# A change to a kernel

A Trainium2 kernel in Tile for eight cores. Each change is traced through the code before it is run; then its result is given, and at the end why.

## The inputs

From the reference program:

~~~python
D_MODEL = 2048
BATCH = 1
SEQ = 256
DEPTH = 2
GRID_W = 64
CTX_LEN = 256
HEAD_DIM = 128
H_A = 4
WIN_H = 8
WIN_W = 16
H_B = 8
KV_B = 2
H_C = 4
DC = HEAD_DIM // 2
Q_BLOCK = 128
ROPE_THETA = 10000.0
EPS = 1e-6
A_W = H_A * HEAD_DIM
B_QW = H_B * HEAD_DIM
B_KW = KV_B * HEAD_DIM
C_W = H_C * HEAD_DIM
GATE_W = 3 * D_MODEL
SPLITS = (A_W, A_W, A_W, A_W, B_QW, B_KW, B_KW, B_QW, C_W, C_W, C_W, C_W, GATE_W)
N_IN = sum(SPLITS)
kernel_name = "hybrid_natten_gqa_diffattn_prefix_dit"
_drawn_inputs = setup_float32
def setup_float32(seed: int = 0) -> dict:
    key = jax.random.key(0)
    ks = jax.random.split(key, 24)
    f32 = jnp.float32
    sd = D_MODEL ** -0.5
    def nrm(k, shape, s):
        return jax.random.normal(k, shape, f32) * s
    return {
        "x": nrm(ks[0], (BATCH, SEQ, D_MODEL), 1.0),
        "c": nrm(ks[1], (BATCH, D_MODEL), 1.0),
        "ctx": nrm(ks[2], (BATCH, CTX_LEN, D_MODEL), 1.0),
        "c_ctx": nrm(ks[3], (D_MODEL,), 1.0),
        "norm_w": 1.0 + nrm(ks[4], (DEPTH, D_MODEL), 0.02),
        "w_ada": nrm(ks[5], (DEPTH, D_MODEL, 3 * D_MODEL), 0.5 * sd),
        "b_ada": nrm(ks[6], (DEPTH, 3 * D_MODEL), 0.01),
        "w_in": nrm(ks[7], (DEPTH, D_MODEL, N_IN), sd),
        "b_gate": nrm(ks[8], (DEPTH, GATE_W), 0.01),
        "rpb": nrm(ks[9], (DEPTH, H_A, 2 * WIN_H - 1, 2 * WIN_W - 1), 0.02),
        "q_norm_w": 1.0 + nrm(ks[10], (DEPTH, HEAD_DIM), 0.02),
        "k_norm_w": 1.0 + nrm(ks[11], (DEPTH, HEAD_DIM), 0.02),
        "lam_q1": nrm(ks[12], (DEPTH, DC), 0.1),
        "lam_k1": nrm(ks[13], (DEPTH, DC), 0.1),
        "lam_q2": nrm(ks[14], (DEPTH, DC), 0.1),
        "lam_k2": nrm(ks[15], (DEPTH, DC), 0.1),
        "subln_w": 1.0 + nrm(ks[16], (DEPTH, HEAD_DIM), 0.02),
        "w_bo_a": nrm(ks[17], (DEPTH, A_W, D_MODEL), A_W ** -0.5),
        "w_bo_b": nrm(ks[18], (DEPTH, B_QW, D_MODEL), B_QW ** -0.5),
        "w_bo_c": nrm(ks[19], (DEPTH, C_W, D_MODEL), C_W ** -0.5),
        "w_out": nrm(ks[20], (DEPTH, D_MODEL, D_MODEL), sd),
        "final_norm_w": 1.0 + nrm(ks[21], (D_MODEL,), 0.02),
    }
def setup_float32(seed=0):
    import zlib
    import numpy as np
    out = dict(_drawn_inputs(seed))
    spreads = {}
    factors = {'norm_w': 8.0,
     'b_ada': 8.0,
     'b_gate': 8.0,
     'rpb': 8.0,
     'q_norm_w': 8.0,
     'k_norm_w': 8.0,
     'lam_q1': 7.184,
     'lam_k1': 5.605,
     'lam_q2': 6.353,
     'lam_k2': 8.0,
     'subln_w': 8.0,
     'final_norm_w': 2.763}
    for name, (base, spread) in spreads.items():
        noise = np.random.default_rng([zlib.crc32(name.encode()), seed]).standard_normal(out[name].shape)
        drawn = base * np.exp(spread * noise) if base else spread * noise
        out[name] = __import__('jax').numpy.asarray(drawn.astype(out[name].dtype))
    for name, factor in factors.items():
        out[name] = (out[name] * factor).astype(out[name].dtype)
    return out
def setup_inputs():
    return {k: jnp.asarray(v).astype(jnp.bfloat16) for k, v in setup_float32(0).items()}
~~~

## The kernel

This version passes the check below. Parts that the changes do not touch are left out, as marked.

~~~python
import math
import numpy as np
import concourse.bass as bass
import concourse.tile as tile
from concourse import mybir
BF = mybir.dt.bfloat16
F16 = mybir.dt.float16
F32 = mybir.dt.float32
I32 = mybir.dt.int32
AF = mybir.ActivationFunctionType
OP = mybir.AluOpType
AX = mybir.AxisListType
GROUP = [list(range(8))]
EPS = 1e-6
# ... lines 15 to 58 left out
def _body(tc, ins, outs, es):
# ... lines 60 to 62 left out
    V, S, G, T, SP = nc.vector, nc.scalar, nc.gpsimd, nc.tensor, nc.sync
    pid = SP.partition_id()
    grp = SP.snap(pid // 4)
# ... lines 66 to 71 left out
    wp = es.enter_context(tc.sbuf_pool(name="wp", bufs=1))
    ap_ = es.enter_context(tc.sbuf_pool(name="act", bufs=1))
    tp = es.enter_context(tc.sbuf_pool(name="tmp", bufs=2))
# ... lines 75 to 77 left out
    def acc(n=512):
        return pacc.tile([128, n], F32, tag="acc", name="acc")
    def ptile(dt=F32, n=512):
        return ptr.tile([128, n], dt, tag="tr", name="tr")
    def after(inst, dep, why):
        tc.add_manual_dep(inst.ins, dep.ins.name, mybir.DependencyInfo(
            mybir.DependencyClass.Sync, mybir.DependencyReason.DATA), reason=why)
    chain = []
    IN_FLIGHT = 3.4
    def wdma(dst, src, paced=True, dep=None):
        n = 1
        for d in src.shape:
            n *= d
        cost = max(0.36, n * 2 / 333e3 * (2 if src.shape[-1] < 256 else 1))
        i = SP.dma_start(out=dst, in_=src)
        if dep is not None:
            after(i, dep, "order")
        if paced:
            tot = 0.0
            for prev, c in reversed(chain):
                if tot >= IN_FLIGHT:
                    after(i, prev, "pace")
                    break
                tot += c
        chain.append((i, cost))
        return i
# ... lines 104 to 109 left out
    G.affine_select(out=ident, in_=ident, pattern=[[1, 128]], compare_op=OP.is_equal, fill=0.0, base=0, channel_multiplier=-1)
# ... lines 111 to 116 left out
    def load_ada(l, parts, paced, first=False):
        src = w_ada[l].rearrange("(k p) n -> p k n", p=128)
        for j in parts:
            for h in range(2):
                t = (wp.tile([128, 8, 256], BF, name="ada", tag="wg%d_%d" % (j, h)) if first
                     else ap_.tile([128, 8, 256], BF, name="ada", tag="adas%d" % h))
                wdma(t[:], src[:, 8 * h:8 * h + 8, bass.ds(pid * 256 + 2048 * j, 256)], paced)
                ada_w[l, j, h] = t
    xT = ap_.tile([128, 2, 512], F32, name="xT")
# ... lines 126 to 144 left out
    def rsqrt(dst, v, n, between=None):
        yi = tp.tile([128, n], I32, tag="rsq_i%d" % n, name="yi")
        y = tp.tile([128, n], F32, tag="rsq_y%d" % n, name="y")
        t = tp.tile([128, n], F32, tag="rsq_t%d" % n, name="t")
        V.tensor_scalar(yi[:], v.bitcast(I32), 1, None, op0=OP.logical_shift_right)
        V.tensor_scalar(y[:].bitcast(I32), yi[:], -1.0, float(0x5F1FFFF9), op0=OP.mult, op1=OP.add)
        c0 = 0.703952253
        for it, (a, b) in enumerate(((-c0, c0 * 2.38924456), (-0.5, 1.5))):
            V.tensor_tensor(t[:], y[:], y[:], op=OP.mult)
            if between:
                between()
            V.scalar_tensor_tensor(t[:], t[:], a, v, op0=OP.mult, op1=OP.mult)
            if between:
                between()
            V.scalar_tensor_tensor(dst if it else y[:], t[:], b, y[:], op0=OP.add, op1=OP.mult)
    def allgather(dst, src, *, pattern="R p f -> S p R f"):
        with tc.collective(replica_groups=GROUP, shared_outs=[dst], sems=1) as cc:
            (recv,) = cc.sems
            inc = cc.remote_dma_broadcast_einops(dst, src, remote_sem=recv, repeat=pattern)
            cc.wait_inc(recv, inc, acquire=[dst])
    def interleave(filler, steps, ratio=1.0):
        due = 0.0
        for _ in steps:
# ... lines 168 to 171 left out
    def drain_gen(g):
        for _ in g:
            pass
# ... lines 175 to 183 left out
    for i in range(2):
        cs = csilu[:, 16 * i:16 * i + 16]
# ... lines 186 to 188 left out
    def ada_cols(l, js):
        for j in js:
            pt = ptile(F32, 16)
            for b in range(2):
                for k in range(16):
                    T.matmul(pt[:, 4 * b:4 * b + 4], ada_w[l, j, k // 8][:, k % 8, b * 128:(b + 1) * 128], cvec[:, k, :],
                             start=k == 0, stop=k == 15)
            o = cp.tile([128, 2, 2], F32, name="ada_%d_%d" % (l, j))
            V.tensor_reduce(o[:], pt[:, 0:8].rearrange("p (b i h) -> p b i h", b=2, i=2), axis=AX.X, op=OP.add)
            bia = vec1[:, 0:28].rearrange("p (b n) -> p b n", b=2)[:, :, 3 * l + j:3 * l + j + 1].to_broadcast([128, 2, 2])
            V.tensor_tensor(o[:], o[:], bia, op=OP.add)
            ada_out[l, j] = o
            yield
    def amul(dst, l):
        nw = vec1[:, 0:28].rearrange("p (b n) -> p b n", b=2)[:, :, 12 + l:13 + l].to_broadcast([128, 2, 2])
        return V.scalar_tensor_tensor(dst.rearrange("p (b i) -> p b i", b=2), ada_out[l, 1][:], 1.0, nw,
                                      op0=OP.add, op1=OP.mult)
# ... lines 206 to 208 left out
    rb0 = [ap_.tile([128, 256], F32, name="rb0_%d" % i, tag="sz%d" % i) for i in range(2)]
    def bcast_cols(cols):
        n = cols.shape[1]
        ps = ptile(F32, 256)
        for i in range(n):
            dgt = tp.tile([128, 128], F32, tag="dgt", name="dgt", bufs=4)
            V.tensor_scalar(dgt[:], ident, cols[:, i:i + 1], None, op0=OP.mult)
            T.matmul(ps[:, i * 128:(i + 1) * 128], ones_f[:], dgt[:], start=True, stop=True)
        return ps
    def own_T():
        for b in range(2):
            pt = ptile(BF, 512)
            for t in range(4):
                T.transpose(pt[:, t * 128:(t + 1) * 128], xown[:, t, b * 128:(b + 1) * 128], identb[:])
            V.tensor_copy(xT[:, b, :], pt[:])
    own_T()
    for t in range(4):
        jk = tp.tile([128, 256], BF, tag="w1k", name="jk", bufs=4)
        S.activation(jk[:], xown[:, t, :], AF.Square, accum_out=ss0[:, t:t + 1])
    allgather(sall0[:], ss0[:])
    tot0 = tp.tile([128, 4], F32, tag="tot", name="tot0")
    V.tensor_reduce(tot0[:], sall0[:].rearrange("p r f -> p f r"), axis=AX.X, op=OP.add)
    V.tensor_scalar(tot0[:], tot0[:], 1.0 / 2048, EPS, op0=OP.mult, op1=OP.add)
    rsqrt(rstd0[:], tot0[:], 4)
    def row0(s):
        V.tensor_copy(rb0[s][:], bcast_cols(rstd0[:, 2 * s:2 * s + 2])[:, 0:256])
    row0(0)
    p1 = ptile(BF, 32)
    for b in range(2):
        T.transpose(p1[:, 14 * b:14 * b + 14], rows1[:, 128 * b:128 * b + 128], identb[0:14, 0:14])
    T.transpose(p1[:, 28:30], rows2[:], identb[0:2, 0:2])
    vec1 = cp.tile([128, 30], F32, name="vec1")
    V.tensor_copy(vec1[:], p1[:, 0:30])
    bgh = cp.tile([128, 2, 6], F32, name="bgh")
    V.tensor_scalar(bgh[:], vec1[:, 0:28].rearrange("p (b n) -> p b n", b=2)[:, :, 6:12], 0.5, None, op0=OP.mult)
    drain_gen(ada_cols(0, (1, 0)))
    a0 = cp.tile([128, 4], F32, name="a0")
    c_done = amul(a0[:], 0)
    w_qkv, w_z, w_g, w_bo, w_o = {}, {}, {}, {}, {}
    NCH = [(0, 2), (2, 4), (4, 6), (6, 10), (10, 13), (13, 16)]
    chunk_of = {k: i for i, (a, b) in enumerate(NCH) for k in range(a, b)}
# ... lines 250 to 265 stand in the diff
            w_z[h] = wp.tile([128, 8, 256], BF, name="wz", tag="wz%d" % h)
            for i, o in enumerate([pid * 128 + grp * 4096 + 1536, 3584 + pid * 128]):
                wdma(w_z[h][:, :, i * 128:(i + 1) * 128], src[:, 8 * h:8 * h + 8, bass.ds(o, 128)])
    def load_g(l, js, dep=None):
        src = w_in[l].rearrange("(k p) n -> p k n", p=128)
        for j in js:
            for h in range(2):
                w_g[j, h] = wp.tile([128, 8, 256], BF, name="wg", tag="wg%d_%d" % (j, h))
                wdma(w_g[j, h][:], src[:, 8 * h:8 * h + 8, bass.ds(6656 + 2048 * j + pid * 256, 256)], dep=dep)
    def load_o(l):
        col = bass.ds(pid * 256, 256)
        def kp(n):
            return ins[n][l].rearrange("(k p) n -> p k n", p=128)[:, :, col]
        for h in range(2):
            w_bo[h] = wp.tile([128, 8, 256], BF, name="wbo", tag="wbo%d" % h)
            w_o[h] = wp.tile([128, 8, 256], BF, name="wo", tag="wo%d" % h)
        wdma(w_bo[0][:, 0:4, :], kp("w_bo_a"))
        wdma(w_bo[0][:, 4:8, :], kp("w_bo_c"))
# ... lines 284 to 301 stand in the diff
        for b in range(2):
            last = V.scalar_tensor_tensor(hown[s][:, 1, b, :], t32[b][:], sh[b], hown[s][:, 0, b, :],
                                          op0=OP.add, op1=OP.subtract)
        hh, hl = (h[s][:].rearrange("p (r b) t -> p r b t", b=2) for h in (h_hi, h_lo))
        mv = [(hh[:, :, b, :], hown[s][:, 0, b, :]) for b in range(2)]
        mv.append((hl.rearrange("p r b t -> p r (b t)"), hown[s][:, 1].rearrange("p b t -> p (b t)")))
        with tc.collective(replica_groups=GROUP, shared_outs=[h_hi[s][:], h_lo[s][:]], sems=3) as cc:
            inc = [cc.remote_dma_broadcast_einops(d, x, remote_sem=cc.sems[i], repeat="R p f -> S p R f")
                   for i, (d, x) in enumerate(mv)]
            for i, (d, x) in enumerate(mv):
                cc.wait_inc(cc.sems[i], inc[i], acquire=[d])
        return last
    lo_done = own_h(0)
    row0(1)
    load_qkv(0, (3,), dep=lo_done, parts=QK)
    load_qkv(0, (4, 5), parts=QK)
    scl = cp.tile([128, 8], F32, name="scl")
    wdma(scl[:], d_sc[bass.ds(pid, 1), :, :].rearrange("o p n -> (o p) n"))
    m1, m2, f_c, f_a = (scl[:, i:i + 1] for i in range(4))
    qkw = cp.tile([128, 2, 2, 128], BF, name="qkw")
    for i, n in enumerate(("q_norm_w", "k_norm_w")):
        wdma(qkw[:, i], ins[n].rearrange("l d -> (l d)").unsqueeze(0).to_broadcast([128, 256]).rearrange("p (l d) -> p l d", l=2))
    lamt = cp.tile([128, 4, 2, 64], BF, name="lamt")
    for i, n in enumerate(("lam_q1", "lam_k1", "lam_q2", "lam_k2")):
# ... lines 326 to 386 stand in the diff
                if not isk:
                    S.copy(qT[:, h, 0, :], pt[:])
                    if hl:
                        V.tensor_tensor(qT[:, h, 1, :], pt[:], qT[:, h, 0, :], op=OP.subtract)
                else:
                    lst = [(0, m1), (1, m2)] if h == 0 else [(2, 128 ** -0.5)]
                    for i, sc in lst:
                        d = kT[:, i, 0, ko:ko + 256]
                        S.activation(d, pt[:], AF.Copy, scale=sc)
                        if hl:
                            V.scalar_tensor_tensor(kT[:, i, 1, ko:ko + 256], pt[:], sc, d, op0=OP.mult, op1=OP.subtract)
                yield
    def scores(l, s, qt, m, qT, kT, nk):
# ... lines 400 to 403 left out
        for i, (a, b) in enumerate(terms):
            T.matmul(ps[:, 0:nk], qT[:, h, a, qt * 128:(qt + 1) * 128], kT[:, m, b, 0:nk],
                     start=i == 0, stop=(i == len(terms) - 1) and not bia)
        if bia:
            T.matmul(ps[:, 256:512], identb[:], bias[l][:, qt, :], start=False, stop=True)
        return ps
    def softmax(ps, nk, tag):
        mx = tp.tile([128, 1], F32, tag="mx", name="mx", bufs=6)
        V.tensor_reduce(mx[:], ps[:, 0:nk], axis=AX.X, op=OP.max, negate=True)
        pe = tp.tile([128, 512], F16, tag="pe" + tag, name="pe")
        sm = tp.tile([128, 1], F32, tag="sm", name="sm", bufs=6)
        S.activation(pe[:, 0:nk], ps[:, 0:nk], AF.Exp, bias=mx[:], accum_out=sm[:])
        return pe, sm
    def recip(sm):
        r = tp.tile([128, 1], F32, tag="rs", name="rs", bufs=6)
        V.reciprocal(r[:], sm[:])
        return r
    def transpose_p(pn, nk, eng):
        pt = ptile(F16, 512)
        for j in range(nk // 128):
            T.transpose(pt[:, j * 128:(j + 1) * 128], pn[:, j * 128:(j + 1) * 128], identh[:])
        o = tp.tile([128, 512], F16, tag="pT", name="pT", bufs=3)
        if eng is S:
            S.copy(o[:, 0:nk], pt[:, 0:nk])
# ... lines 428 to 430 left out
    def attend(l, s, qt, qT, kT, vt, szt, omine, os=None):
# ... lines 432 to 440 left out
        rl = tp.tile([128, 1], F32, tag="rl", name="rl")
        V.tensor_tensor(rl[:], r2[:], neglam[l][:], op=OP.mult)
        V.tensor_scalar(pe2[:, 0:nk], pe2[:, 0:nk], rl[:], None, op0=OP.mult)
        pa = tp.tile([128, 512], F16, tag="pa", name="pa")
        V.scalar_tensor_tensor(pa[:, 0:nk], pe1[:, 0:nk], r1[:], pe2[:, 0:nk], op0=OP.mult, op1=OP.add)
# ... lines 446 to 456 left out
        jk = tp.tile([128, 128], BF, tag="sqj", name="sqj")
# ... lines 458 to 469 left out
        on = tp.tile([128, 128], F16, tag="on", name="on")
# ... lines 471 to 476 left out
        T.transpose(pt[:], on[:], identh[:])
        V.scalar_tensor_tensor(omine[:, 0, os], pt[:], subw[l][:], szt[:, 0, qs], op0=OP.mult, op1=OP.mult)
    def both(a, b, lag=3):
        a, b = iter(a), iter(b)
        live = [True, True]
        n = 0
        while any(live):
            for i, g in enumerate((a, b)):
                if live[i] and (i == 0 or n >= lag or not live[0]):
                    try:
                        next(g)
                        yield
                    except StopIteration:
                        live[i] = False
            n += 1
    def silu_z(h, szt, g=8):
        for b in range(2):
            ps = acc()
            for k in range(16):
                T.matmul(ps[:, 0:256], w_z[k // 8][:, k % 8, b * 128:(b + 1) * 128], h(k), start=k == 0, stop=k == 15)
                if k % g == g - 1 and k < 15:
                    yield
            th = tp.tile([128, 256], F32, tag="w1k", name="zth", bufs=4)
            S.activation(th[:], ps[:, 0:256], AF.Tanh, scale=0.5)
            V.scalar_tensor_tensor(szt[:, b, :], th[:], 1.0, ps[:, 0:256], op0=OP.add, op1=OP.mult)
            yield
    def gate_blocks(l, todo, tg, g=8, hf=None):
        for j, b, s in todo:
            h = hf or (lambda k: h_hi[s][:, k, :])
            ps = acc()
            for k in range(16):
                T.matmul(ps[:, 0:256], w_g[j, k // 8][:, k % 8, b * 128:(b + 1) * 128], h(k), start=k == 0, stop=k == 15)
                if k % g == g - 1 and k < 15:
                    yield
            S.activation(tg[s][:, j, b, :], ps[:, 0:256], AF.Tanh, scale=0.5, bias=bgh[:, b, 3 * l + j:3 * l + j + 1])
            yield
    def merge_y(oall, tg, ymine, t0, n):
        for b in range(2):
            tmp = []
            for j, wi, feats in ((0, 0, [(r, 0, r) for r in range(4)]),
                                 (2, 0, [(4 + r, 0, 4 + r) for r in range(4)]),
                                 (1, 1, [(r, 1, r) for r in range(8)])):
                ps = acc()
                for i, (r, which, kk) in enumerate(feats):
                    T.matmul(ps[:, 0:n], w_bo[wi][:, kk, b * 128:(b + 1) * 128], oall[:, r, which, :],
                             start=i == 0, stop=i == len(feats) - 1)
                t = tp.tile([128, 256], F32, tag="w1k", name="ym", bufs=4)
                V.scalar_tensor_tensor(t[:, 0:n], tg[:, j, b, t0:t0 + n], 1.0, ps[:, 0:n], op0=OP.add, op1=OP.mult)
                tmp.append(t)
                if j == 2:
                    V.tensor_tensor(tmp[0][:, 0:n], tmp[0][:, 0:n], tmp[1][:, 0:n], op=OP.add)
            V.tensor_tensor(ymine[:, b, :], tmp[0][:, 0:n], tmp[2][:, 0:n], op=OP.add)
            yield
    def ag3(dst, src):
# ... lines 531 to 551 stand in the diff
    qT0 = [ap_.tile([128, 2, 2, 256], F16, name="qT0_%d" % s, tag="qT0_%d" % s) for s in range(2)]
    sz = [ap_.tile([128, 2, 256], F32, name="sz%d" % s, tag="sz%d" % s) for s in range(2)]
    tg = [ap_.tile([128, 3, 2, 256], F16, name="tg%d" % s) for s in range(2)]
    omine = [ap_.tile([128, 2, 256], F16, name="omine%d" % s, tag="om%d" % s) for s in range(2)]
    ymine = [ap_.tile([128, 2, 256], F16, name="ymine%d" % s, tag="ym%d" % s) for s in range(2)]
    tmc0 = ap_.tile([128, 2, 2, 2, 128], F32, name="tm0_0", tag="tmq0")
    load_z(0)
    load_ada(0, (2,), True)
    tab = cp.tile([128, 4, 2, 128], F32, name="tab")
    wdma(tab[:], d_tab[bass.ds(pid, 1), :, :].rearrange("o p (i t d) -> p (o i) t d", i=4, t=2))
    wmask = cp.tile([128, 256], BF, name="wmask")
    wdma(wmask[:], d_mask[bass.ds(pid, 1), :, :].rearrange("o p n -> (o p) n"))
    rp_s = nc.dram_tensor("rpb_scratch", [2, 7, 64, 128], BF)
    bias = [cp.tile([128, 2, 256], BF, name="bias%d" % l) for l in range(2)]
    pads = []
    for l in range(2):
        pad = cp.tile([7, 128], BF, name="pad%d" % l)
        V.memset(pad[:], 0.0)
        SP.dma_start(out=pad[:, 48:79], in_=ins["rpb"][l, bass.ds(hd, 1), 4:11, :].rearrange("o r c -> (o r) c"))
        pads.append(pad)
    load_g(0, (0,))
    for l in range(2):
        wdma(rp_s[l], pads[l][:].unsqueeze(1).to_broadcast([7, 64, 128]))
    load_g(0, (1,))
    for l in range(2):
        for qt in range(2):
            for r2 in range(2):
                r = 2 * qt + r2
                base = rp_s[l, 3 - r:7 - r]
                src = bass.AP(tensor=base.tensor, offset=base.offset + 63, ap=[[127, 64], [64 * 128, 4], [1, 64]])
                wdma(bias[l][64 * r2:64 * r2 + 64, qt, :].rearrange("p (j k) -> p j k", j=4), src)
    load_ada(1, (1,), True)
    load_g(0, (2,))
    fw = cp.tile([128, 256], BF, name="fw")
    load_o(0)
    load_ada(1, (0,), True)
    wdma(fw[:], ins["final_norm_w"][bass.ds(pid * 256, 256)].unsqueeze(0).to_broadcast([128, 256]))
    neglam, subw = [], []
    exl = [None, None]
    def lam_a():
        for l in range(2):
            pr = tp.tile([128, 2, 64], F32, tag="lamp", name="lamp", bufs=1)
            V.tensor_tensor(pr[:], lamt[:, 0::2, l, :], lamt[:, 1::2, l, :], op=OP.mult)
            sm = tp.tile([128, 2], F32, tag="lams", name="lams")
            V.tensor_reduce(sm[:], pr[:], axis=AX.X, op=OP.add)
            exl[l] = tp.tile([128, 2], F32, tag="lame", name="lame")
            S.activation(exl[l][:], sm[:], AF.Exp)
    def lam_b():
        for l in range(2):
            neglam.append(cp.tile([128, 1], F32, name="neglam%d" % l))
            subw.append(cp.tile([128, 1], F32, name="subw%d" % l))
        li = [0.8 - 0.6 * math.exp(-0.3 * l) for l in range(2)]
        for l in range(2):
            V.tensor_tensor(neglam[l][:], exl[l][:, 1:2], exl[l][:, 0:1], op=OP.subtract)
        for l in range(2):
            V.tensor_scalar(subw[l][:], vec1[:, 28 + l:29 + l], 0.5 * (1 - li[l]), f_c, op0=OP.mult, op1=OP.mult)
        for l in range(2):
            V.tensor_scalar(neglam[l][:], neglam[l][:], -li[l], f_c, op0=OP.add, op1=OP.mult)
# ... lines 610 to 621 stand in the diff
    ad = [ada_cols(0, (2,)), ada_cols(1, (1,)), ada_cols(1, (0,)), ada_cols(1, (2,))]
    def fill_c():
# ... lines 624 to 635 stand in the diff
            next(px, None)
            yield
        drain_gen(ad.pop(0))
# ... lines 639 to 644 stand in the diff
        yield from heads_T(0, tmc0, qT0[0], kT0, 0)
        yield from both(attend(0, 0, 0, qT0[0], kT0, v0, sz[0], omine[0]),
                        attend(0, 0, 1, qT0[0], kT0, v0, sz[0], omine[0]))
    oall = [ap_.tile([128, 8, 2, 256], F16, name="oall%d" % s, tag="ex%d" % s) for s in range(2)]
    qT0x = ap_.tile([128, 2, 2, 256], F16, name="qT0x", tag="qT0_1")
    yall = [ap_.tile([128, 8, 2, 256], F16, name="yall%d" % s, tag="ex%d" % (2 + s)) for s in range(2)]
    g0 = cp.tile([128, 2, 2], F32, name="g0h")
    a1 = cp.tile([128, 4], F32, name="a1")
    hmine = [ap_.tile([128, 2, 256], F16, name="hmine0", tag="hm0")]
    h1x = ap_.tile([128, 2, 16, 128], F16, name="h1x", tag="hhi1")
    hmx = [ap_.tile([128, 2, 128], F16, name="hmx%d" % i, tag="hm1" if i else "hmx") for i in range(2)]
    sqx = [ap_.tile([128, 2, 128], BF, name="sqx%d" % i, tag="om%d" % i) for i in range(2)]
    smx = [cp.tile([128, 1], F32, name="smx%d" % i) for i in range(2)]
# ... lines 658 to 662 left out
    def x_steps(l, tmx, qT, kT, v):
        yield from heads_T(l, tmx, qT, kT, 256)
        yield from both(attend(l, 1, 0, qT, kT, v, sz[1], omine[1]),
                        attend(l, 1, 1, qT, kT, v, sz[1], omine[1]))
    def rstd_of(every, rs):
        tot = tp.tile([128, 2], F32, tag="tot", name="tot")
        V.tensor_reduce(tot[:], every[:].rearrange("p r f -> p f r"), axis=AX.X, op=OP.add)
        V.tensor_scalar(tot[:], tot[:], 1.0 / 2048, EPS, op0=OP.mult, op1=OP.add)
        rsqrt(rs[:], tot[:], 2)
    sqs = {}
    def res_out(s):
        sq = sqs[s] = ap_.tile([128, 2, 256], BF, tag="ym%d" % s, name="sqx")
        for b in range(2):
            ps = acc()
            for k in range(16):
                T.matmul(ps[:, 0:256], w_o[k // 8][:, k % 8, b * 128:(b + 1) * 128], yall[s][:, k // 2, k % 2, :],
# ... lines 679 to 681 left out
            xs = xT[:, b, 256 * s:256 * s + 256]
            V.scalar_tensor_tensor(xs, ps[:, 0:256], g0[:, b, 1 - s:2 - s], xs, op0=OP.mult, op1=OP.add)
            S.activation(sq[:, b, :], xs, AF.Square)
            yield
    def stats_out(s):
        pss = ptile(F32, 16)
        for tt in range(2):
            for b in range(2):
                T.matmul(pss[:, tt:tt + 1], sqs[s][:, b, tt * 128:(tt + 1) * 128], ones_b[:], start=b == 0, stop=b == 1)
        V.tensor_copy(smine[s][:], pss[:, 0:2])
        allgather(sall[s][:], smine[s][:])
    h_sent = {}
    def send_h(s):
        rb = bcast_cols(rst[s][:])
        for b in range(2):
            hx = tp.tile([128, 256], F32, tag="w1k", name="hx", bufs=4)
            c_ = 2 * b + 1 - s
            V.scalar_tensor_tensor(hx[:], xT[:, b, 256 * s:256 * s + 256], a1[:, c_:c_ + 1], rb[:, 0:256],
                                   op0=OP.mult, op1=OP.mult)
            S.activation(hmine[s][:, b, :], hx[:], AF.Identity, bias=ada_out[1, 0][:, b, 1 - s:2 - s])
        allgather(h_hi[s][:].rearrange("p (r b) t -> p r (b t)", b=2), hmine[s][:].rearrange("p b t -> p (b t)"))
    def send_hx(tt):
        rb = bcast_cols(rsx[tt][:])
        for b in range(2):
            hx = tp.tile([128, 256], F32, tag="w1k", name="hx", bufs=4)
            V.scalar_tensor_tensor(hx[:, 0:128], xT[:, b, 256 + 128 * tt:384 + 128 * tt], a1[:, 2 * b:2 * b + 1], rb[:, 0:128],
                                   op0=OP.mult, op1=OP.mult)
            last = S.activation(hmx[tt][:, b, :], hx[:, 0:128], AF.Identity, bias=ada_out[1, 0][:, b, 0:1])
        allgather(h1x[:, tt].rearrange("p (r b) t -> p r (b t)", b=2), hmx[tt][:].rearrange("p b t -> p (b t)"))
        return last
    def out_x(tt):
        sq = sqx[tt]
        for b in range(2):
# ... lines 715 to 720 left out
            S.activation(sq[:, b, :], xs, AF.Square)
    def stats_x(tt):
        pss = ptile(F32, 16)
        for b in range(2):
            T.matmul(pss[:, 0:1], sqx[tt][:, b, :], ones_b[:], start=b == 0, stop=b == 1)
        V.tensor_copy(smx[tt][:], pss[:, 0:1])
        allgather(sax[tt][:], smx[tt][:])
    def rstd_x(tt):
        tot = tp.tile([128, 1], F32, tag="tot1", name="tot")
        V.tensor_reduce(tot[:], sax[tt][:].rearrange("p r f -> p f r"), axis=AX.X, op=OP.add)
        V.tensor_scalar(tot[:], tot[:], 1.0 / 2048, EPS, op0=OP.mult, op1=OP.add)
        rsqrt(rsx[tt][:], tot[:], 1)
    def fill_x():
        for u, _ in enumerate(gate_blocks(0, [(j, b, 0) for j in range(3) for b in range(2)], tg)):
            if u == 3:
                drain_gen(ad.pop(0))
                amul(a1[:], 1)
            yield
        yield from merge_y(oall[0], tg[0], ymine[0], 0, 256)
        ag3(yall[0][:], ymine[0][:])
        yield from gate_blocks(0, [(0, 0, 1), (0, 1, 1), (1, 0, 1)], tg)
        V.tensor_scalar(g0[:], ada_out[0, 2][:], 0.5, None, op0=OP.mult)
        yield from res_out(0)
        for u, _ in enumerate(gate_blocks(0, [(1, 1, 1), (2, 0, 1), (2, 1, 1)], tg)):
# ... lines 745 to 751 left out
    def fill_all():
        yield from fill_c()
# ... lines 754 to 756 left out
        yield from fill_x()
    def steps_c():
        yield from c_steps()
        ag3(oall[0][:], omine[0][:])
    fa = fill_all()
    for _ in range(5):
        next(fa)
    interleave(fa, steps_c())
    interleave(fa, x_steps(0, tmx0, qT0x, kT0, v0), 1.25)
    ag3(oall[1][:], omine[1][:])
    drain_gen(fa)
    drain_gen(ad.pop(0))
    gb = ap_.tile([128, 256], F32, name="gb")
    gps = bcast_cols(ada_out[1, 2][:, :, 0])
    V.tensor_scalar(gb[:], gps[:], 0.5, None, op0=OP.mult)
    drain_gen(merge_y(oall[1], tg[1], ymine[1], 0, 256))
    ag3(yall[1][:], ymine[1][:])
    xres = ap_.tile([128, 2, 256], F32, name="xres", tag="qT0_0")
    kT1 = ap_.tile([128, 3, 1, 512], F16, name="kT1", tag="kT0")
    qT1 = ap_.tile([128, 2, 1, 256], F16, name="qT1", tag="qT0_1")
    v1 = [ap_.tile([128, 2, 256], F16, name="v1_%d" % s, tag="v%d" % s) for s in range(2)]
    tmc = ap_.tile([128, 2, 1, 2, 128], F16, name="tmc", tag="tmq0")
    tmx = ap_.tile([128, 2, 2, 2, 128], F16, name="tmx", tag="tmq1")
# ... lines 780 to 793 stand in the diff
    stats_x(0)
    out_x(1)
    rstd_x(0)
    kv_c(1, range(4, 9))
    stats_x(1)
    send_hx(0)
    kv_c(1, range(9, 16))
    rstd_x(1)
# ... lines 802 to 815 stand in the diff
        for tt in range(2):
            pt = ptile(F32, 256)
            for b in range(2):
                T.transpose(pt[:, b * 128:(b + 1) * 128], xT[:, b, 256 + tt * 128:256 + tt * 128 + 128], ident)
            S.copy(xres[:, tt, :], pt[:])
        yield from silu_z(hx_at, sz[1], 4)
        yield from gate_blocks(1, [(j, b, 1) for j in range(3) for b in range(2)], tg, 4, hx_at)
    oq = [ap_.tile([128, 2, 128], F16, name="oq%d" % i, tag="om%d" % i) for i in range(2)]
    oaq = [ap_.tile([128, 8, 2, 128], F16, name="oaq%d" % i, tag="ex%d" % i) for i in range(2)]
    def tile1(qt):
# ... lines 826 to 833 stand in the diff
    interleave(f1, steps1(), 1.5)
    drain_gen(f1)
    yq = [ap_.tile([128, 2, 128], F16, name="yq%d" % i, tag="hm%d" % i) for i in range(2)]
    yaq = [ap_.tile([128, 8, 2, 128], F16, name="yaq%d" % i, tag="ex%d" % (2 + i)) for i in range(2)]
    fall = [ap_.tile([128, 8, 256], F16, name="fall%d" % i, tag="hhi%d" % i) for i in range(2)]
    for i in range(2):
        drain_gen(merge_y(oaq[i], tg[1], yq[i], i * 128, 128))
        ag3(yaq[i][:], yq[i][:])
    fin = ap_.tile([128, 2, 256], F16, name="fin", tag="ym0")
    xf = ap_.tile([128, 2, 256], F32, name="xf", tag="sz0")
    fss = [cp.tile([128, 1], F32, name="fss%d" % i) for i in range(2)]
    fsa = [cp.tile([128, 8, 1], F32, name="fsa%d" % i) for i in range(2)]
    rsf = cp.tile([128, 2], F32, name="rsf")
    def last_out(tt):
        ps = acc(256)
        for k in range(16):
            T.matmul(ps[:, 0:256], yaq[tt][:, k // 2, k % 2, :], w_o[k // 8][:, k % 8, :], start=k == 0, stop=k == 15)
        V.tensor_tensor(xf[:, tt, :], ps[:, 0:256], gb[:], op=OP.mult)
        yield
        V.tensor_tensor(xf[:, tt, :], xf[:, tt, :], xres[:, tt, :], op=OP.add)
        jf = tp.tile([128, 256], F32, name="jf", tag="w1k", bufs=4)
        S.activation(jf[:], xf[:, tt, :], AF.Square, accum_out=fss[tt][:])
        yield
        V.tensor_tensor(fin[:, tt, :], xf[:, tt, :], fw[:], op=OP.mult)
        with tc.collective(replica_groups=GROUP, shared_outs=[fall[tt][:], fsa[tt][:]], sems=2) as cc:
            inc = [cc.remote_dma_broadcast_einops(d, x, remote_sem=cc.sems[i], repeat="R p f -> S p R f")
                   for i, (d, x) in enumerate(((fsa[tt][:], fss[tt][:]), (fall[tt][:], fin[:, tt, :])))]
            for i, d in enumerate((fsa[tt][:], fall[tt][:])):
                cc.wait_inc(cc.sems[i], inc[i], acquire=[d])
        yield
    def last_scale(tt, between=None):
        tot = tp.tile([128, 1], F32, tag="totf", name="totf")
        V.tensor_reduce(tot[:], fsa[tt][:].rearrange("p r f -> p f r"), axis=AX.X, op=OP.add)
        V.tensor_scalar(tot[:], tot[:], 1.0 / 2048, EPS, op0=OP.mult, op1=OP.add)
        rsqrt(rsf[:, tt:tt + 1], tot[:], 1, between)
        ot = ap_.tile([128, 8, 256], BF, name="ot%d" % tt, tag="adas%d" % tt)
        V.tensor_scalar(ot[:, 0:6], fall[tt][:, 0:6], rsf[:, tt:tt + 1], None, op0=OP.mult)
        S.activation(ot[:, 6:8], fall[tt][:, 6:8], AF.Copy, scale=rsf[:, tt:tt + 1])
        for q, a, b in ((SP, 0, 6), (S, 6, 8)):
            q.dma_start(out=out[0, tt * 128:(tt + 1) * 128, a * 256:b * 256], in_=ot[:, a:b].rearrange("p r n -> p (r n)"))
    drain_gen(last_out(0))
    lo1 = last_out(1)
    last_scale(0, lambda: next(lo1, None))
    drain_gen(lo1)
    last_scale(1)
~~~

## The check

Each version is built for the chip and then run in the instruction-level simulator with its race detector on. The run must end, and the outputs must be finite and agree with the reference within bounds. A version can fail by a data race, a semaphore race, a deadlock, NaN or inf, wrong values, a read of memory that it has not written, or a refusal by the build. The simulator fills memory that was never written with NaN and refuses most reads of bytes that still belong to an earlier tile. Tile gives a tile its slot at its first write; tiles of one tag take their slots in the order in which the code first writes them, while other ready work may be reordered; a deadlock over slots is found when the kernel is built.

## Change 1, to the kernel above

~~~diff
--- before.py
+++ after.py
@@ -250,16 +250,17 @@
     def wq(k, a, b):
         i = chunk_of[k]
         return w_qkv[i][:, k - NCH[i][0], a:b]
+    COLS = (0, 128, 256, 384, 416, 448, 576)
     def load_qkv(l, chunks, dep=None, parts=(0, 1, 2, 3, 4, 5)):
         src = w_in[l].rearrange("(k p) n -> p k n", p=128)
         base = pid * 128 + grp * 4096
-        offs = [base, 2048 + pid * 128, base + 512, 3072 + grp * 128, base + 1024, 3328 + grp * 128]
+        offs = [base, 2048 + pid * 128, base + 512, 3072 + pid * 32, 3328 + pid * 32, base + 1024]
         for i in chunks:
             a, b = NCH[i]
             if 0 in parts:
-                w_qkv[i] = wp.tile([128, b - a, 768], BF, name="wqkv", tag="wqkv%d" % i)
+                w_qkv[i] = wp.tile([128, b - a, 576], BF, name="wqkv", tag="wqkv%d" % i)
             for g in parts:
-                wdma(w_qkv[i][:, :, g * 128:(g + 1) * 128], src[:, a:b, bass.ds(offs[g], 128)], dep=dep)
+                wdma(w_qkv[i][:, :, COLS[g]:COLS[g + 1]], src[:, a:b, bass.ds(offs[g], COLS[g + 1] - COLS[g])], dep=dep)
     def load_z(l):
         src = w_in[l].rearrange("(k p) n -> p k n", p=128)
         for h in range(2):
@@ -284,18 +285,20 @@
         wdma(w_bo[1][:], kp("w_bo_b"))
         for h in range(2):
             wdma(w_o[h][:], kp("w_out")[:, 8 * h:8 * h + 8, :])
-    QK, VV = (0, 1, 2, 3), (4, 5)
+    QK, VV = (0, 1, 2, 3, 4), (5,)
     load_qkv(0, (0, 1, 2), parts=QK)
     h_hi = [ap_.tile([128, 16, 256], F16, name="hhi%d" % s, tag="hhi%d" % s) for s in range(2)]
     h_lo = [ap_.tile([128, 16, 256], F16, name="hlo%d" % s, tag="ex%d" % (2 + s)) for s in range(2)]
     hown = [ap_.tile([128, 2, 2, 256], F16, name="hown%d" % s, tag="tmq%d" % s) for s in range(2)]
-    def own_h(s):
+    def own_h(s, dep=None):
         t32 = []
         for b in range(2):
             c_ = 2 * b + 1 - s
             t32.append(tp.tile([128, 256], F32, tag="w1k", name="t32", bufs=4))
-            V.scalar_tensor_tensor(t32[b][:], xT[:, b, 256 * s:256 * s + 256], a0[:, c_:c_ + 1], rb0[s][:],
-                                   op0=OP.mult, op1=OP.mult)
+            i = V.scalar_tensor_tensor(t32[b][:], xT[:, b, 256 * s:256 * s + 256], a0[:, c_:c_ + 1], rb0[s][:],
+                                       op0=OP.mult, op1=OP.mult)
+            if dep is not None:
+                after(i, dep, "order")
         sh = [ada_out[0, 0][:, b, 1 - s:2 - s] for b in range(2)]
         for b in range(2):
             S.activation(hown[s][:, 0, b, :], t32[b][:], AF.Identity, bias=sh[b])
@@ -326,61 +329,98 @@
         wdma(lamt[:, i], ins[n].rearrange("l d -> (l d)").unsqueeze(0).to_broadcast([128, 128]).rearrange("p (l d) -> p l d", l=2))
     load_qkv(0, range(6), parts=VV)
     def prep(l, s, pss, tmaj, has_q=True, tts=(0, 1)):
-        nq = 2 if has_q else 1
-        n = len(tts) * nq
-        srcs = [p.rearrange("p (q h d) -> p q h d", q=nq, h=2) for p in pss]
-        ss = tp.tile([128, 4], F32, tag="sqs", name="sqs")
-        for i in range(len(tts)):
-            for q in range(nq):
-                jk = tp.tile([128, 128], BF, tag="sqj", name="sqj")
-                S.activation(jk[:], srcs[i][:, q, 1, :], AF.Square, accum_out=ss[:, i * nq + q:i * nq + q + 1])
+        n = len(tts)
+        srcs = [p.rearrange("p (q h d) -> p q h d", q=2, h=2) if has_q else p.rearrange("p (q h d) -> p q h d", q=1, h=1)
+                for p in pss]
         if s == 0:
             for i, tt in enumerate(tts):
-                S.copy(tmaj[:, tt, 0:nq, 0, :], srcs[i][:, :, 0, :])
-        yield
-        v = tp.tile([128, 4], F32, tag="sqv", name="sqv")
+                S.copy(tmaj[:, tt, 0:(2 if has_q else 1), 0, :], srcs[i][:, :, 0, :])
+        if not has_q:
+            return
+        ss = tp.tile([128, 2], F32, tag="sqs", name="sqs")
+        for i in range(n):
+            jk = tp.tile([128, 128], BF, tag="sqj", name="sqj")
+            S.activation(jk[:], srcs[i][:, 0, 1, :], AF.Square, accum_out=ss[:, i:i + 1])
+        yield
+        v = tp.tile([128, 2], F32, tag="sqv", name="sqv")
         V.tensor_scalar(v[:, 0:n], ss[:, 0:n], 1.0 / 128, EPS, op0=OP.mult, op1=OP.add)
-        rs = tp.tile([128, 4], F32, tag="sqr", name="sqr")
+        rs = tp.tile([128, 2], F32, tag="sqr", name="sqr")
         rsqrt(rs[:, 0:n], v[:, 0:n], n)
         yield
         for i, tt in enumerate(tts):
             src, dst = srcs[i], tmaj[:, tt]
             if s == 0:
-                for q in range(nq):
-                    V.scalar_tensor_tensor(dst[:, q, 1, :], src[:, q, 1, :], rs[:, i * nq + q:i * nq + q + 1],
-                                           qkw[:, q + 2 - nq, l, :], op0=OP.mult, op1=OP.mult)
+                V.scalar_tensor_tensor(dst[:, 0, 1, :], src[:, 0, 1, :], rs[:, i:i + 1], qkw[:, 0, l, :],
+                                       op0=OP.mult, op1=OP.mult)
                 continue
             cs = tab[:, :, tt, :]
-            qb = tp.tile([128, 2, 128], F32, tag="w1k", name="qb", bufs=4)
-            for q in range(2):
-                V.scalar_tensor_tensor(qb[:, q, :], src[:, q, 1, :], rs[:, 2 * i + q:2 * i + q + 1], qkw[:, q, l, :],
-                                       op0=OP.mult, op1=OP.mult)
-            t1 = tp.tile([128, 2, 2, 128], F32, tag="rt1", name="rt1", bufs=1)
-            t2 = tp.tile([128, 2, 2, 128], F32, tag="rt2", name="rt2", bufs=1)
+            qb = tp.tile([128, 128], F32, tag="w1k", name="qb", bufs=4)
+            V.scalar_tensor_tensor(qb[:], src[:, 0, 1, :], rs[:, i:i + 1], qkw[:, 0, l, :], op0=OP.mult, op1=OP.mult)
+            t1 = tp.tile([128, 3, 128], F32, tag="rt1", name="rt1", bufs=1)
+            t2 = tp.tile([128, 3, 128], F32, tag="rt2", name="rt2", bufs=1)
+            for a in range(2):
+                G.tensor_tensor(t2[:, 2, 64 * a:64 * a + 64], qb[:, 64 * (1 - a):64 * (1 - a) + 64],
+                                cs[:, 3, 64 * a:64 * a + 64], op=OP.mult)
             ca = cs[:, 0, :].unsqueeze(1).to_broadcast([128, 2, 128])
-            cb = cs[:, 2, :].unsqueeze(1).to_broadcast([128, 2, 128])
-            for a in range(2):
-                sb_ = cs[:, 3, 64 * a:64 * a + 64].unsqueeze(1).to_broadcast([128, 2, 64])
-                G.tensor_tensor(t2[:, :, 1, 64 * a:64 * a + 64], qb[:, :, 64 * (1 - a):64 * (1 - a) + 64], sb_, op=OP.mult)
-            V.tensor_tensor(t1[:, :, 0, :], src[:, :, 0, :], ca, op=OP.mult)
+            V.tensor_tensor(t1[:, 0:2, :], src[:, :, 0, :], ca, op=OP.mult)
             yield
             for a in range(2):
                 sc_ = cs[:, 1, :].rearrange("p (m a j) -> p m a j", m=2, a=2)[:, :, a, :]
                 for q in range(2):
                     xi = src[:, q, 0, :].rearrange("p (m a j) -> p m a j", m=2, a=2)[:, :, 1 - a, :]
-                    xo = t2[:, q, 0, :].rearrange("p (m a j) -> p m a j", m=2, a=2)[:, :, a, :]
+                    xo = t2[:, q, :].rearrange("p (m a j) -> p m a j", m=2, a=2)[:, :, a, :]
                     V.tensor_tensor(xo, xi, sc_, op=OP.mult)
-            V.tensor_tensor(t1[:, :, 1, :], qb[:], cb, op=OP.mult)
-            V.tensor_tensor(dst, t1[:], t2[:], op=OP.add)
-            yield
+            V.tensor_tensor(t1[:, 2, :], qb[:], cs[:, 2, :], op=OP.mult)
+            V.tensor_tensor(dst[:, :, 0, :], t1[:, 0:2, :], t2[:, 0:2, :], op=OP.add)
+            V.tensor_tensor(dst[:, 0, 1, :], t1[:, 2, :], t2[:, 2, :], op=OP.add)
+            yield
+    def send_kv(pss, tag="kva"):
+        km = tp.tile([128, 2, 64], F32, tag="km", name="km", bufs=1)
+        for tt in range(2):
+            S.copy(km[:, tt, :], pss[tt])
+        ka = ap_.tile([128, 8, 2, 64], F32, tag=tag, name="kva")
+        allgather(ka[:].rearrange("p r t c -> p r (t c)"), km[:].rearrange("p t c -> p (t c)"))
+        return ka
+    def prep_kb(l, s, ka, tmaj, v, kq):
+        tm = tp.tile([128, 4, 2, 64], F32, tag="rt1", name="ktm", bufs=1)
+        V.tensor_scalar(tm[:], ka[:, 0:4], f_a, None, op0=OP.mult)
+        kb = tp.tile([128, 2, 128], F32, tag="w1k", name="kb", bufs=4)
+        for tt in range(2):
+            for d, c in ((kb[:, tt, :], 0), (v[:, tt, 128:256], 32)):
+                V.scalar_tensor_tensor(d.rearrange("p (r c) -> p r c", r=4), ka[:, 4:8, tt, c:c + 32], f_c,
+                                       tm[:, :, tt, c:c + 32], op0=OP.mult, op1=OP.add)
+        ss = tp.tile([128, 2], F32, tag="sqs", name="sqs")
+        for tt in range(2):
+            jk = tp.tile([128, 128], BF, tag="sqj", name="sqj")
+            S.activation(jk[:], kb[:, tt, :], AF.Square, accum_out=ss[:, tt:tt + 1])
+        yield
+        vv = tp.tile([128, 2], F32, tag="sqv", name="sqv")
+        V.tensor_scalar(vv[:], ss[:], 1.0 / 128, EPS, op0=OP.mult, op1=OP.add)
+        rs = tp.tile([128, 2], F32, tag="sqr", name="sqr")
+        rsqrt(rs[:], vv[:], 2)
+        yield
+        dst = tmaj[:, :, kq, 1, :]
+        kn = dst if s == 0 else tp.tile([128, 2, 128], F32, tag="w1k", name="kn", bufs=4)[:]
+        for tt in range(2):
+            V.scalar_tensor_tensor(kn[:, tt, :], kb[:, tt, :], rs[:, tt:tt + 1], qkw[:, 1, l, :], op0=OP.mult, op1=OP.mult)
+        if s == 0:
+            return
+        t1 = tp.tile([128, 2, 128], F32, tag="rt1", name="kt1", bufs=1)
+        t2 = tp.tile([128, 2, 128], F32, tag="rt2", name="kt2", bufs=1)
+        for a in range(2):
+            V.tensor_tensor(t2[:, :, 64 * a:64 * a + 64], kn[:, :, 64 * (1 - a):64 * (1 - a) + 64],
+                            tab[:, 3, :, 64 * a:64 * a + 64], op=OP.mult)
+        yield
+        V.tensor_tensor(t1[:], kn, tab[:, 2], op=OP.mult)
+        V.tensor_tensor(dst, t1[:], t2[:], op=OP.add)
     def heads_T(l, tmaj, qT, kT, ko, has_q=True):
         hl = l == 0
         dt = F32 if hl else F16
         idn = ident if hl else identh[:]
         nq = 2 if has_q else 1
-        for q in range(nq):
-            isk = q == nq - 1
-            for h in range(2):
+        for h in range(2):
+            for q in range(nq):
+                isk = q == nq - 1
                 pt = ptile(dt, 256)
                 for tt in range(2):
                     T.transpose(pt[:, tt * 128:(tt + 1) * 128], tmaj[:, tt, q, h, :], idn)
@@ -531,21 +571,22 @@
         allgather(dst.rearrange("p r a t -> p r (a t)"), src.rearrange("p a t -> p (a t)"))
     def qk_ctx_units(s, pq, head):
         order = [(k, 0) for k in list(range(0, head, 2)) + list(range(1, head, 2))] + [(k, 1) for k in range(head)]
-        order += [(k, i) for k in range(head, 16) for i in range(2)]
+        order += [(k, i) for k in range(head, 16) for i in ((0, 1) if k < 15 else (1, 0))]
         for n, (k, i) in enumerate(order):
+            w = 416 if i else 448
             for tt in range(2):
-                T.matmul(pq[tt][:], (h_hi, h_lo)[i][s][:, k, tt * 128:(tt + 1) * 128], wq(k, 0, 512),
-                         start=n == 0, stop=n == 31)
+                last = T.matmul(pq[tt][:, 0:w], (h_hi, h_lo)[i][s][:, k, tt * 128:(tt + 1) * 128], wq(k, 0, w),
+                                start=n == 0, stop=n == 31)
             if n % 2:
-                yield
+                yield last
     def v_units(h, v):
         for tt in range(2):
-            pvv = acc(256)
+            pvv = acc(128)
             for k in range(16):
-                T.matmul(pvv[:, 0:256], h(k, tt), wq(k, 512, 768), start=k == 0, stop=k == 15)
+                T.matmul(pvv[:, 0:128], h(k, tt), wq(k, 448, 576), start=k == 0, stop=k == 15)
                 if k % 8 == 7 and k < 15:
                     yield
-            S.copy(v[:, tt, :], pvv[:, 0:256])
+            S.copy(v[:, tt, 0:128], pvv[:, 0:128])
             yield
     kT0 = ap_.tile([128, 3, 2, 512], F16, name="kT0", tag="kT0")
     v0 = [ap_.tile([128, 2, 256], F16, name="v0_%d" % s, tag="v%d" % s) for s in range(2)]
@@ -610,12 +651,14 @@
         for l in range(2):
             V.scalar_tensor_tensor(subw[l][:], f_a, 0.5, subw[l][:], op0=OP.mult, op1=OP.add)
     pqc = [acc(), acc()]
-    for u, _ in enumerate(qk_ctx_units(0, pqc, 4)):
-        if u == 12:
+    for u, mm in enumerate(qk_ctx_units(0, pqc, 4)):
+        if u == 9:
             lam_a()
-        if u == 14:
+        if u == 11:
             lam_b()
-    own_h(1)
+        if u == 13:
+            own_h(1, mm)
+    kac = send_kv([p[:, 384:448] for p in pqc])
     drain_gen(prep(0, 0, [p[:] for p in pqc], tmc0))
     drain_gen(v_units(lambda k, tt: h_hi[0][:, k, tt * 128:(tt + 1) * 128], v0[0]))
     tmx0 = ap_.tile([128, 2, 2, 2, 128], F32, name="tm0_1", tag="tmq1")
@@ -624,12 +667,16 @@
         zc = silu_z(lambda k: h_hi[0][:, k, :], sz[0])
         pqx = [acc(), acc()]
         for u, _ in enumerate(qk_ctx_units(1, pqx, 8)):
+            if u == 1:
+                kc = prep_kb(0, 0, kac, tmc0, v0[0], 1)
+                drain_gen(kc)
             yield
             if u in (5, 6, 7, 8):
                 next(zc)
                 yield
             if u == 9:
                 drain_gen(ad.pop(0))
+        kax = send_kv([p[:, 384:448] for p in pqx])
         px = prep(0, 1, [p[:] for p in pqx], tmx0)
         next(px)
         for _ in v_units(lambda k, tt: h_hi[1][:, k, tt * 128:(tt + 1) * 128], v0[1]):
@@ -639,6 +686,8 @@
         for u, _ in enumerate(silu_z(lambda k: h_hi[1][:, k, :], sz[1])):
             if u == 0:
                 drain_gen(px)
+                kx = prep_kb(0, 1, kax, tmx0, v0[1], 1)
+            next(kx, None)
             V.scalar_tensor_tensor(bias[u // 2][:, u % 2, :], bias[u // 2][:, u % 2, :], f_a, wmask[:], op0=OP.mult, op1=OP.add)
             yield
     def c_steps():
@@ -780,14 +829,14 @@
     pc = [acc(), acc()]
     def kv_c(tt, ks):
         for k in ks:
-            T.matmul(pc[tt][:], h_hi[0][:, k, tt * 128:(tt + 1) * 128], wq(k, 256, 768), start=k == 0, stop=k == 15)
+            T.matmul(pc[tt][:, 0:320], h_hi[0][:, k, tt * 128:(tt + 1) * 128], wq(k, 256, 576), start=k == 0, stop=k == 15)
         if k == 15:
-            S.copy(v1[0][:, tt, :], pc[tt][:, 256:512])
+            S.copy(v1[0][:, tt, 0:128], pc[tt][:, 192:320])
     def qk_x(tt):
         pq = acc()
         for k in range(16):
-            T.matmul(pq[:], h1x[:, tt, k, :], wq(k, 0, 512), start=k == 0, stop=k == 15)
-        return prep(1, 1, [pq[:]], tmx, tts=(tt,))
+            T.matmul(pq[:, 0:448], h1x[:, tt, k, :], wq(k, 0, 448), start=k == 0, stop=k == 15)
+        return prep(1, 1, [pq[:]], tmx, tts=(tt,)), pq
     kv_c(0, range(16))
     out_x(0)
     kv_c(1, range(0, 4))
@@ -802,14 +851,13 @@
     h_last = send_hx(1)
     load_g(1, range(3), dep=h_last)
     load_o(1)
-    pc_ = prep(1, 0, [p[:, 0:256] for p in pc], tmc, has_q=False)
-    next(pc_)
-    px = qk_x(0)
-    drain_gen(pc_)
+    drain_gen(prep(1, 0, [p[:, 0:128] for p in pc], tmc, has_q=False))
+    kac = send_kv([p[:, 128:192] for p in pc], "adas0")
+    px, pq0 = qk_x(0)
     drain_gen(px)
-    px = qk_x(1)
+    px, pq1 = qk_x(1)
+    kax = send_kv([pq0[:, 384:448], pq1[:, 384:448]], "adas1")
     drain_gen(px)
-    drain_gen(heads_T(1, tmc, None, kT1, 0, has_q=False))
     hx_at = lambda k: h1x[:, :, k, :]
     def fill1():
         yield from v_units(lambda k, tt: h1x[:, tt, k, :], v1[1])
@@ -826,8 +874,27 @@
         yield from attend(1, 1, qt, qT1, kT1, v1, sz[1], oq[qt], slice(0, 128))
         ag3(oaq[qt][:], oq[qt][:])
     def steps1():
-        yield from heads_T(1, tmx, qT1, kT1, 256)
-        yield from both(tile1(0), tile1(1), 5)
+        hc = heads_T(1, tmc, None, kT1, 0, has_q=False)
+        hx = heads_T(1, tmx, qT1, kT1, 256)
+        next(hc)
+        yield
+        for _ in range(2):
+            next(hx)
+            yield
+        drain_gen(prep_kb(1, 0, kac, tmc, v1[0], 0))
+        yield
+        next(hx)
+        kx = prep_kb(1, 1, kax, tmx, v1[1], 1)
+        ta, tb = tile1(0), tile1(1)
+        next(ta)
+        next(kx)
+        yield
+        drain_gen(hc)
+        drain_gen(kx)
+        yield
+        drain_gen(hx)
+        yield
+        yield from both(ta, tb, 4)
     f1 = fill1()
     for _ in range(6):
         next(f1)
~~~

### Trace

1. Hunks in order.
 - `COLS`, `load_qkv`: weight chunk narrows from 768 to 576 columns (tags `wqkv%d`); K/V offsets become `3072 + pid * 32` and `3328 + pid * 32`.
 - `QK`, `VV`, `own_h(s, dep)`: five parts, then one; a manual PE-to-DVE edge.
 - `prep`: handles only q and the first K head; `rt1`, `rt2`, `sqs`, `sqv`, `sqr` change shape.
 - `send_kv`, `prep_kb`: new tags `km`, `kva`, reuse of `adas0`, `adas1`; new allgathers.
 - `heads_T`: h becomes the outer loop.
 - `qk_ctx_units`, `v_units`: matmul widths 448/416 and 128; the last matmul is yielded.
 - Layer-0 driver and `fill_c`: `own_h(1, mm)` at u 13, `kac`, `kc`, `kax`, `kx`.
 - Layer 1: `kv_c` 320 wide, `qk_x` returns `pq`, two sends, `steps1` reordered.

2. Column map. From `SPLITS`, B's K starts at 2048+1024 = 3072, V at 3328, B's gate at 3584. Eight cores times 32 columns cover each 256-wide range. Ranks 0 to 3 hold KV head 0, ranks 4 to 7 head 1. Destinations: part 3 to 384:416, part 4 to 416:448, part 5 (`base + 1024`, first V) to 448:576. `COLS` has 7 bounds for 6 parts. `if 0 in parts` still allocates in the QK call, before the VV call. All 576 columns are filled under the names read later.

3. PSUM accumulation in `qk_ctx_units`. With head 4: 4 high, 4 low, 12*2 = 32 entries; with head 8: 8+8+16 = 32. n=0 is (0,0), w=448, start. Low terms write 0:416. Does a narrower term leave 416:448 unclosed? The tail for k=15 is (1,0), so n=31 is the high term with w=448 and stop. The Trainium skill says a start clears the bank's written bits and later matmuls add where the bit is set; n=0 set all 448. Columns 416:448 get high terms only, as V did in the old `v_units`. The sum is right.

4. Are columns 448:512 of `pqc`, `pqx`, `pq`, never written, read? `prep` reads `srcs[i][:, :, 0, :]` (0:128, 256:384) and `[:, 0, 1, :]` (128:256); `send_kv` reads 384:448. Nothing reads the rest.

5. `own_h(1, mm)`. Sixteen yields, u=0..15; at u=13 `mm` is a matmul already issued. The DVE op waits for it; it needs `h_hi[0]`, `h_lo[0]` and weights ordered after `own_h(0)`. `rb0[1]` comes from `row0(1)` before. Nothing PE needs up to u=13 comes from `own_h(1)`, so there is no cycle. Its outputs are `hhi1` and `ex3`, not the s=0 buffers.

6. `send_kv`. `S.copy` moves PSUM [128,64] into `km` F32 [128,2,64]; ScalarE may read PSUM. `ka` is [128,8,2,64], flattened to p r 128, matching the "S p R f" pattern with f=128. `kax` in layer 0 shares `kva` with `kac`. Could a fast peer write into `kva` while `kac` is read here? The destination is declared in `shared_outs`, as for every gather, and `kc`, the only reader of `kac`, is drained at u==1, before `kax` is sent. The slot's release precedes the new tile's first write. `km` with bufs=1 likewise waits for the first send.

7. `prep_kb` arithmetic. `tm = ka[:, 0:4] * f_a`, then `ka[:, 4:8] * f_c + tm`. `subw` uses `f_a` with 0.5 for the non-differential group, so `f_a` is 1 on group 0 and `f_c` on group 1; pid//4 is also the KV head of query head pid. Each d viewed as (r c), r=4, c=32, has 128 entries in rank order; c=0 is K, c=32 is V. All operands are SBUF starting at partition 0. The K weight is `qkw[:, 1, l, :]`. Rotation: `tab[:, 3, :, 64a:64a+64]` is [2,64] and pairs with kn's other half; `tab[:, 2]` is [2,128]. It is the old cs[3], cs[2] formula.

8. Slots of `rt1`, bufs=1. `tm` (2048 B) is last read by the four STTs; `kt1` is written later. `px` is drained at u==0 before `kx` starts, so tiles go t1, t1, tm, kt1 with no access of an older tile depending on a newer one. Size stays at the old 2048 B. `w1k`, four slots: kb, zth, kn, zth in `kx`'s lifetime; kb ends where kn is made. No cycle.

9. Does `kx` finish? For s=1 it yields after the squares, after rsqrt and after t2, so a fourth `next` runs the tail. `silu_z` yields 2 per b, so u=0..3 gives exactly four. `tmx0[:, :, 1, 1, :]` is written at u=3.

10. Is that before x's `heads_T` reads it? `fill_c` has 16+4+4+4 = 28 yields, 5 taken early. Old code needed the 25th (px drained) before the first x step, that is N ≥ 20 steps in `steps_c`; the lines of `attend` that fix N are partly left out. With h outer, K's h=1 read is the 4th x step, after three more steps at ratio 1.25, hence at least three more fills: 5+20+3 = 28. The lower bound the old order requires is enough, and `fill_c`'s yields are unchanged. The old need was real: `drain_gen(px)` wrote q of `tmx0`. V columns 128:256 were written at next 1. For context, `kc` is drained within the first five nexts, so `tmc0` and `v0[0]` are complete before `steps_c`.

11. `prep` itself. t1/t2 are [3,128]: rows 0:2 for q,k head 0, row 2 for q of B. GpSimd touches only `qb`, `tab` and `t2`, all SBUF. PSUM appears once per DVE op. `has_q=False`: [128,128] reshaped to (1,1,128), copied into `tmc[:, tt, 0:1, 0, :]`, then return.

12. Layer 1 slices. `kv_c` multiplies `wq(k, 256, 576)`: 0:128 first K, 128:192 K/V shard, 192:320 first V. The copies use just these. `pq0` now lives past `pq1`; does PSUM run out? `pqx` two plus zc's `acc` already needs three live slots, and `pc` is freed by `send_kv` and `prep` copies that need nothing later. This closes.

13. `adas0/1`. kva is 8*2*64*4 = 4096 B, equal to 8*256*2. The last ada reader, `ada_cols(1, (2,))`, is drained before `gb`; `ot%d` comes after `prep_kb` has read. No overlap.

14. `steps1`. hc first: K h0 from `prep`. hx twice: q h0, k h0. `prep_kb(1, 0, ...)` drained, then hx q h1. `next(ta)` runs before kT1 index 2 is written (`drain_gen(hc)`, `drain_gen(hx)`). Would attend's first portion score m=2? The lines up to its yields are left out. What prints shows the pe1/pe2 differential pair (m 0 and 1, both head h=0) first; kT1 indices 0 and 1 and qT1 h0 are ready. `kx` and hx are drained before `both`. v1[1]'s first half comes from `v_units`, four of the six early fills.

15. Space: weights shrink 16*192*2 = 6144 B; `kva` 4096 plus `km` 512 are added. It shrinks.

16. Weighing: no fault is found. The riskiest new accesses are x's K read of `tmx0` (closed by four `next(kx, None)` and the h-outer `heads_T`, step 10) and `next(ta)` before kT1 index 2, resting partly on an unseen first yield. The forecast is a pass.

Verdict before the run: it passes the check (chance of passing: 82 in 100).

### Result

The version passed the check.

## Why change 1 passed

A near version deadlocked:

~~~text
concourse.bass_interp.DeadlockException: Deadlock detected!
Tile kva_2259 (needed by I-2260, InstRemoteDMABroadcastHostgenTriggerAnt from kernel.py::161) is waiting for a slot of tag 'kva' (without tag= or offset=, a tile's tag is its name) of pool 'act' (bufs=1); all of that tag's slots are held by kva_2186.
If the tiles on a line above must be live at the same time, raise bufs= for their tag or give some of them another tag.
Core 0, ins I-2261, InstRegisterAlu from kernel.py::161 deadlocked waiting for instruction I-2260, InstRemoteDMABroadcastHostgenTriggerAnt from kernel.py::161 to start in instruction I-2261
[cut]
~~~

From that version to this one:

~~~diff
--- before.py
+++ after.py
@@ -375,9 +375,9 @@
             V.tensor_tensor(dst[:, 0, 1, :], t1[:, 2, :], t2[:, 2, :], op=OP.add)
             yield
-    def send_kv(pss):
+    def send_kv(pss, tag="kva"):
         km = tp.tile([128, 2, 64], F32, tag="km", name="km", bufs=1)
         for tt in range(2):
             S.copy(km[:, tt, :], pss[tt])
-        ka = ap_.tile([128, 8, 2, 64], F32, tag="kva", name="kva")
+        ka = ap_.tile([128, 8, 2, 64], F32, tag=tag, name="kva")
         allgather(ka[:].rearrange("p r t c -> p r (t c)"), km[:].rearrange("p t c -> p (t c)"))
         return ka
@@ -853,9 +853,9 @@
     load_o(1)
     drain_gen(prep(1, 0, [p[:, 0:128] for p in pc], tmc, has_q=False))
-    kac = send_kv([p[:, 128:192] for p in pc])
+    kac = send_kv([p[:, 128:192] for p in pc], "adas0")
     px, pq0 = qk_x(0)
     drain_gen(px)
     px, pq1 = qk_x(1)
-    kax = send_kv([pq0[:, 384:448], pq1[:, 384:448]])
+    kax = send_kv([pq0[:, 384:448], pq1[:, 384:448]], "adas1")
     drain_gen(px)
     hx_at = lambda k: h1x[:, :, k, :]
~~~

The tightest place is layer 1. `kac` is gathered before `qk_x(0)` and first read by `prep_kb(1, 0, kac, tmc, v1[0], 0)` in `steps1`, while `kax` is gathered after `qk_x(1)`. Both tiles are live at once. The arguments `"adas0"` and `"adas1"` give each its own slot.

In the near version both carried tag `kva` in pool `act` with bufs=1. The message shows `kva_2259` waiting for the slot held by `kva_2186`, needed by the broadcast I-2260, with I-2261 behind it. The message does not say why the readers of `kac` could not run first. Likely they are stuck behind that broadcast: `tm` takes the single `rt1` slot after the `t1` of the second `px`, and that `t1` is released only after GpSimd's `t2` product, which the code writes after the second send.

The deciding rule comes from the message and the code: a bufs=1 tag cannot hold two tiles whose lives overlap. Layer 0 may share `kva`, because `drain_gen(kc)` at u==1 puts all reads of `kac` before the send of `kax`. The `adas` slots are free by then: `drain_gen(ad.pop(0))` finished the last `ada_cols` before `gb`, and `ot%d` is written only after `prep_kb`.

On a chip. No chip run of this version is shown, and a pass in the simulator leaves that open.

The trace in hindsight. The forecast was right. Step 13 came nearest to the decision: it recounted 8*2*64*4 = 4096 bytes against 8*256*2, and placed the tags between the last ada reader and `ot%d`. It did not ask why layer 1 needs two tags; step 6 asked about sharing only in layer 0, so the overlapping lives of the two layer 1 gathers went untested. Step 10 rested on the left-out body of `interleave` and `attend` for its count, step 12 on the unprinted size of the accumulator pool, step 14 on an unseen first yield of `attend`. The pass settles those three for this build and the simulator.

To carry over. When a gathered tile's reader is moved behind a second gather, list which tiles are live together and compare that number with the `bufs` of their tag, in each layer separately.
